# A change to a kernel

A Trainium2 kernel in Tile. Each change is traced through the code before it is run; then its result is given, and at the end why.

## The inputs

From the reference program:

~~~python
D_MODEL = 1024
BATCH = 1
SEQ = 256
DEPTH = 2
N_MIXERS = 2
N_SSM_LAYERS = (DEPTH + 1) // 2
N_ATTN_LAYERS = DEPTH // 2
SSM_WIDTH = D_MODEL
SSM_GROUP = 16
SSM_GROUPS = SSM_WIDTH // SSM_GROUP
SSM_STATE = 64
DT_MIN = 1e-3
DT_MAX = 1e-1
HEAD_DIM = 128
N_HEADS = D_MODEL // HEAD_DIM
ATTN_WIDTH = N_HEADS * HEAD_DIM
ROT_DIM = HEAD_DIM // 4
ROPE_THETA = 500000.0
MOBA_BLOCK = 256
MOBA_TOPK = 3
Q_CHUNK = 128
NORM_EPS = 1e-6
kernel_name = "hybrid_s5_moba_interleaved"
_drawn_inputs = setup_inputs
def setup_inputs(seed: int = 0) -> dict:
    key = jax.random.key(seed)
    ks = jax.random.split(key, 20)
    f32 = jnp.float32
    na, nb = N_SSM_LAYERS, N_ATTN_LAYERS
    G, P, C = SSM_GROUPS, SSM_STATE, SSM_GROUP
    x = jax.random.normal(ks[0], (BATCH, SEQ, D_MODEL), f32)
    norm_g = 1.0 + 0.02 * jax.random.normal(ks[1], (DEPTH, D_MODEL), f32)
    ssm_w_in = jax.random.normal(ks[2], (na, D_MODEL, 2 * SSM_WIDTH), f32) * D_MODEL ** -0.5
    ssm_a_re = -0.5 + 0.01 * jax.random.normal(ks[3], (na, G, P), f32)
    ssm_a_im = (jnp.pi * jnp.arange(P, dtype=f32))[None, None, :] + 0.01 * jax.random.normal(ks[4], (na, G, P), f32)
    ssm_log_dt = jax.random.uniform(ks[5], (na, G), f32, minval=float(np.log(DT_MIN)), maxval=float(np.log(DT_MAX)))
    ssm_b_re = jax.random.normal(ks[6], (na, G, P, C), f32) * (2 * C) ** -0.5
    ssm_b_im = jax.random.normal(ks[7], (na, G, P, C), f32) * (2 * C) ** -0.5
    ssm_c_re = jax.random.normal(ks[8], (na, G, C, P), f32) * P ** -0.5
    ssm_c_im = jax.random.normal(ks[9], (na, G, C, P), f32) * P ** -0.5
    ssm_d = jax.random.normal(ks[10], (na, SSM_WIDTH), f32)
    ssm_w_glu = jax.random.normal(ks[11], (na, SSM_WIDTH, SSM_WIDTH), f32) * SSM_WIDTH ** -0.5
    ssm_b_glu = 0.01 * jax.random.normal(ks[12], (na, SSM_WIDTH), f32)
    ssm_w_out = jax.random.normal(ks[13], (na, SSM_WIDTH, D_MODEL), f32) * SSM_WIDTH ** -0.5
    attn_w_in = jax.random.normal(ks[14], (nb, D_MODEL, 4 * ATTN_WIDTH), f32) * D_MODEL ** -0.5
    attn_q_gain = 1.0 + 0.02 * jax.random.normal(ks[15], (nb, HEAD_DIM), f32)
    attn_k_gain = 1.0 + 0.02 * jax.random.normal(ks[16], (nb, HEAD_DIM), f32)
    attn_w_out = jax.random.normal(ks[17], (nb, ATTN_WIDTH, D_MODEL), f32) * ATTN_WIDTH ** -0.5
    return {"x": x, "norm_g": norm_g, "ssm_w_in": ssm_w_in, "ssm_a_re": ssm_a_re,
            "ssm_a_im": ssm_a_im, "ssm_log_dt": ssm_log_dt, "ssm_b_re": ssm_b_re,
            "ssm_b_im": ssm_b_im, "ssm_c_re": ssm_c_re, "ssm_c_im": ssm_c_im,
            "ssm_d": ssm_d, "ssm_w_glu": ssm_w_glu, "ssm_b_glu": ssm_b_glu,
            "ssm_w_out": ssm_w_out, "attn_w_in": attn_w_in, "attn_q_gain": attn_q_gain,
            "attn_k_gain": attn_k_gain, "attn_w_out": attn_w_out}
def setup_inputs(seed=0):
    import zlib
    import numpy as np
    out = dict(_drawn_inputs(seed))
    spreads = {}
    factors = {'norm_g': 7.234,
     'ssm_a_re': 8.0,
     'ssm_a_im': 3.15,
     'ssm_log_dt': 3.205,
     'ssm_b_re': 4.369,
     'ssm_b_im': 4.462,
     'ssm_c_re': 4.43,
     'ssm_c_im': 4.402,
     'ssm_b_glu': 8.0,
     'attn_q_gain': 8.0,
     'attn_k_gain': 8.0}
    for name, (base, spread) in spreads.items():
        noise = np.random.default_rng([zlib.crc32(name.encode()), seed]).standard_normal(out[name].shape)
        drawn = base * np.exp(spread * noise) if base else spread * noise
        out[name] = __import__('jax').numpy.asarray(drawn.astype(out[name].dtype))
    for name, factor in factors.items():
        out[name] = (out[name] * factor).astype(out[name].dtype)
    return out
~~~

## The kernel

This version passes the check below. Parts that the changes do not touch are left out, as marked.

~~~python
# ... lines 1 to 5 stand in the diff
from concourse import mybir
from concourse._compat import with_exitstack
import concourse._compat as _compat
def _warn_once_fixed(msg, *args, **kwargs):
    pass
_compat.warn_once_per_call_stack = _warn_once_fixed
_compat.log.warn_once_per_call_stack = _warn_once_fixed
F = mybir.dt.float32
FR = mybir.dt.float32r
I32 = mybir.dt.int32
# ... lines 16 to 18 left out
D = 1024
S = 256
NG, NC, NP = 64, 16, 64
T = 4
M = S // T
H = 8
HD = 128
# ... lines 26 to 30 left out
C_N = 536
def constants():
    c = np.zeros((128, C_N), np.float32)
    c[:, C_ID:C_ID + 128] = np.eye(128)
    for g in range(NG):
        fq, j = divmod(g, 32)
        jp, j2 = divmod(j, 2)
# ... lines 38 to 44 left out
    for i in range(2):
        pos = (128 * i + np.arange(128)).astype(np.float32)
        ang = (pos[:, None] * inv[None, :]).astype(np.float64)
        co, si = np.cos(ang), np.sin(ang)
        o = C_CS + 64 * i
        c[:, o:o + 64] = np.concatenate([co, co, -si, si], axis=1)
    c[:, C_I16:C_I16 + 16] = np.arange(128)[:, None] % 32 == 16 + np.arange(16)[None, :]
# ... lines 52 to 64 stand in the diff
        e.tensor_tensor(out=o, in0=a, in1=b, op=op)
    def stt(e, o, a, s, b, op0, op1):
        e.scalar_tensor_tensor(o, a, s, b, op0=op0, op1=op1)
    def ts(e, o, a, s1, s2=None, op0=MUL, op1=None):
        if op1 is None:
            e.tensor_scalar(o, a, s1, None, op0=op0)
        else:
            e.tensor_scalar(o, a, s1, s2, op0=op0, op1=op1)
    def act(o, i, f=AF.Copy, **k):
        A.activation(o, i, f, **k)
# ... lines 75 to 85 stand in the diff
        plan.append(ap(w, k * 128 * width + col0, [[width, 128], [1, 1024]]))
    def plan_n(w, width, col0):
        plan.append(ap(w, col0, [[width, 128], [128 * width, 8], [1, 128]]))
# ... lines 89 to 99 left out
    for c in (0, 2, 4, 1, 3, 5):
        for k in range(4):
            plan_cols(w_in2, 4 * D, 512 * c, k)
    for n in range(8):
        plan_n(w_in2, 4 * D, 3 * D + 128 * n)
# ... lines 105 to 116 stand in the diff
                dst = dst.rearrange("p (k n) -> p k n", k=src.ap[1][1])
# ... lines 118 to 201 stand in the diff
        p = p4[:, S * (k % 4):S * (k % 4) + S]
        for i in range(2):
            PE.transpose(p[:, 128 * i:128 * i + 128], x8[:, i, 128 * k:128 * k + 128], ident)
# ... lines 205 to 210 left out
    for c in range(2):
        for i in range(2):
            A.activation(junk[:, 0:512], x8[:, i, 512 * c:512 * c + 512], AF.Square,
                         accum_out=ss4[:, 2 * i + c:2 * i + c + 1])
# ... lines 215 to 225 stand in the diff
        v = t[:, o:o + n]
        if len(dims) == 2:
# ... lines 228 to 231 left out
    lx, n1, n2, r1, r2, p1, dt, th, num, den, dn, iv, nr = (cut(sa, 64 * q, 64) for q in range(13))
# ... lines 233 to 236 left out
    ts(V, n2, n1, MAGIC, op0=SUB)
# ... lines 238 to 258 left out
    act(ar, an2, AF.Sin, scale=TWO_PI)
# ... lines 260 to 278 left out
    ax = small([128, 2, 4, 64])
    tt(V, ax[:, :, 3], fu, bc(iv[:, None, :], [128, 2, 64]), MUL)
    m1, m2 = cut(sb, 512, 2, 3, 64), cut(sx, 0, 2, 3, 64)
    for ri, m in ((0, m1), (1, m2)):
# ... lines 283 to 290 stand in the diff
            p = wide()
            pv = p.rearrange("p (c i) -> p c i", c=16)
            for c in range(16):
                PE.transpose(pv[:, c], bn[:, r:r + 2, :, c].rearrange("p r q -> p (r q)"), perm)
            act(d, pv.rearrange("p c i -> p i c"), AF.Copy, scale=(1.0 if r == 0 else sgn))
    def c_turn():
        for d, r in ((cst_, 0), (csw, 1)):
            p = wide()
            for b in range(8):
                PE.transpose(p[:, 128 * b:128 * b + 128], cn[:, b, r:r + 2].rearrange("p r q -> p (r q)"), ident)
            pv = p.rearrange("p (f jp j c) -> p jp f j c", f=2, j=2, c=16)
# ... lines 302 to 308 stand in the diff
        sh = [128, 16, 4, 16]
        t1, t2, X[b] = tmp("t1", 2), tmp("t2", 2), tmp("X", 3)
        v = lambda t: t.rearrange("p (i s c) -> p i s c", i=16, s=4)
        aw = lambda ri: bc(ax[:, ri, :, i].rearrange("p s i -> p i s")[:, :, :, None], sh)
        tt(V, v(t1), aw(0), bc(bst[:, i][:, :, None, :], sh), MUL)
# ... lines 314 to 320 stand in the diff
                o = 512 * h + 128 * q
                PE.transpose(p[:, 128 * q:128 * q + 128], X[b][:, o:o + 128], ident)
            act(XT[b][:, 4 * h:4 * h + 4].rearrange("p a b -> p (a b)"), p)
# ... lines 324 to 326 left out
    def u_step(hf, k):
        if k == 0:
            UA[hf] = [uz(), uz()]
        if k % 2 == 0:
# ... lines 331 to 342 stand in the diff
            if s % 2:
                act(o, i, AF.Copy, scale=rum[:, s:s + 1])
            else:
                ts(V, o, i, rum[:, s:s + 1])
        for b in range(2):
            p = acc()
            for q in range(4):
                j = 8 * b + 2 * q
# ... lines 351 to 357 stand in the diff
    t4 = small([128, 32])
    def rotations(q):
        x = slice(8 * q, 8 * q + 8)
# ... lines 361 to 371 stand in the diff
    for h in range(2):
        ln = slice(64 * h, 64 * h + 64)
        act(t4[ln], tau[ln].rearrange("p (x j) -> p x j", j=2)[:, :, h], AF.Copy, scale=4.0)
        act(a4[ln], mg[ln, 0].rearrange("p (x j) -> p x j", j=2)[:, :, h])
    def y_table(b):
        i = slice(16 * b, 16 * b + 16)
        sh = [128, 16, 4, 16]
        t1, t2 = tmp("t1", 2), tmp("t2", 2)
        v = lambda t: t.rearrange("p (i s c) -> p i s c", i=16, s=4)
        aw = lambda ri: bc(apw[:, ri, :, i].rearrange("p s i -> p i s")[:, :, :, None], sh)
        tt(V, v(t1), aw(0), bc(cst_[:, i][:, :, None, :], sh), MUL)
        tt(G, v(t2), aw(1), bc(csw[:, i][:, :, None, :], sh), MUL)
        act(Y[:, i, 0], cst_[:, i])
        tt(V, Y[:, i, 4:0:-1], v(t1), v(t2), SUB)
# ... lines 386 to 392 stand in the diff
                    xv = X[b].rearrange("p (i x) -> p i x", i=16)
                    PE.matmul(p[32 * ct:32 * ct + 32, 64 * jl:64 * jl + 64], xv[:, i, 32:64],
                              Y[:, 16 * b + i, 0:4].rearrange("p k c -> p (k c)"), start=True, stop=True)
        pv = p[:, 0:256].rearrange("p (j k) -> p j k", j=4)
        x = slice(4 * b, 4 * b + 4)
        act(KS[:, x, 16:64], pv[:, :, 16:64])
        tt(V, KS[:, x, 0:16], pv[:, :, 0:16], dm[:, x], ADD)
    vts = {}
    def ssm_in(b):
        p = wide()
# ... lines 403 to 408 stand in the diff
                        rows = slice(64 * j2, 64 * j2 + 64)
                        PE.matmul(p[rows, o:o + 64], XT[b][rows, 2 * jl + f, 64 * r:64 * r + 64],
                                  U[rows, 4 * b + jl, 64 * f:64 * f + 64], start=True, stop=True)
        vts[b] = p
    PSTS = {}
    pbuf = [tmp(f"P{i}") for i in range(2)]
    def rotate(b):
# ... lines 416 to 422 stand in the diff
        sh = [128, 2, 512]
        v = lambda t: t.rearrange("p (r x) -> p r x", r=2)
        q = v(vts[b])
        t1, t2, t3 = tmp("t1", 2), tmp("t2", 2), tmp("t3")
        tt(V, v(t1), q, bc(ec[:, None, :], sh), MUL)
        tt(V, v(t2), q[:, ::-1], bc(es[:, None, :], sh), MUL)
        tt(V, v(t1)[:, 0], v(t1)[:, 0], v(t2)[:, 0], ADD)
        tt(V, v(t1)[:, 1], v(t1)[:, 1], v(t2)[:, 1], SUB)
        for ri in range(2):
            V.tensor_tensor_scan(v(t2)[:, ri], d0, v(t1)[:, ri], 0.0, op0=MUL, op1=ADD)
        tt(V, v(t1), v(t2), bc(ec[:, None, :], sh), MUL)
        tt(G, v(t3), v(t2)[:, ::-1], bc(es[:, None, :], sh), MUL)
        pb = pbuf[b % 2]
# ... lines 436 to 445 stand in the diff
    def ssm_out(b):
        p = wide()
        for j2 in range(2):
# ... lines 449 to 455 stand in the diff
                            lt, rt = U[rows, jp, 64 * f:64 * f + 64], W[rows, 2 * jp + f]
                        else:
# ... lines 458 to 464 stand in the diff
        for t in range(4):
            PE.transpose(q[:, 128 * t:128 * t + 128], ys[:, t].rearrange("p j c -> p (j c)"), ident)
        for f in range(2):
            n = 4 * f + b
            act(yT[:, n].rearrange("p (m t) -> p t m", t=4),
                q.rearrange("p (t f m) -> p t f m", t=4, f=2)[:, :, f], AF.Gelu_apprx_tanh)
    for t in pbuf:
        G.memset(t.rearrange("p (g m) -> p g m", m=M)[:, :, 0:1], 0.0)
    def w_table(hf):
        Wv = W.rearrange("p (jp f) x -> p jp f x", f=2)
        jp = slice(8 * hf, 8 * hf + 8)
        for s in range(4):
# ... lines 477 to 485 stand in the diff
            load_to(8 + n + AHEAD)
            for k in range(8):
                PE.matmul(p[:, S * (n % 2):S * (n % 2) + S], raw[8 + n][:, 128 * k:128 * k + 128], xT[:, k],
# ... lines 489 to 570 stand in the diff
        split_to(16 + n + 2)
        hi, lo = whl[16 + n]
# ... lines 573 to 587 stand in the diff
        gts[n] = (gh, gl)
    def out_step(n, base, accs):
        split_to(base + n + 2)
        hi, lo = whl[base + n]
# ... lines 592 to 602 left out
    def to_lanes(src, hi, lo, gains, ks):
        for k in ks:
            p = acc()
            for i in range(2):
                PE.transpose(p[:, 128 * i:128 * i + 128], src[:, i, 128 * k:128 * k + 128], ident)
# ... lines 608 to 637 stand in the diff
            cs = cst[:, C_CS + 64 * i:C_CS + 64 * i + 64]
            tt(V, rt[:, r, i, 0], cs[:, 0:32], g, MUL)
# ... lines 640 to 648 stand in the diff
            if k % 2 == 0:
                split_to(base + k // 2 + 2)
            hi, lo = whl[base + k // 2]
            cs = slice((k % 2) * 512, (k % 2) * 512 + 512)
            for i in range(2):
                t = slice(128 * i, 128 * i + 128)
                mm3(ps[i], (hh[:, k, t], hl[:, k, t]), (hi[:, cs], lo[:, cs]), k == 0, k == 7)
        return ps
# ... lines 657 to 663 stand in the diff
            ms = small_t([128, 4])
# ... lines 665 to 671 stand in the diff
            tt(V, ra, n[:, :, 0:32], bc(rt[:, r, i, 0][:, None, :], sh), MUL)
            sh2 = [128, 4, 2, 16]
# ... lines 674 to 678 left out
            for h in range(4):
                PE.transpose(p[:, 128 * h:128 * h + 128], n[:, h], ident)
            act(dst[:, 4 * half:4 * half + 4, 128 * i:128 * i + 128],
                p[:, 0:512].rearrange("p (h t) -> p h t", h=4), AF.Copy, scale=gcol[:, r:r + 1])
# ... lines 683 to 695 stand in the diff
        mx = small_t([128, 2])
        V.tensor_reduce(mx[:, 0:1], s[:, 0], axis=mybir.AxisListType.X, op=MAX)
        V.tensor_reduce(mx[:, 1:2], s[:, 1:3].rearrange("p b k -> p (b k)"), axis=mybir.AxisListType.X, op=MAX)
        nm = small_t([128, 2])
        ts(V, nm, mx, -HD ** -0.5)
        sm = small_t([128, 2])
# ... lines 702 to 704 left out
        V.reciprocal(iv_, sm)
        ts(V, s[:, 0], s[:, 0], iv_[:, 0:1])
        ts(V, s[:, 1:3], s[:, 1:3], iv_[:, 1:2])
# ... lines 708 to 714 stand in the diff
        PE.matmul(o, VV[:, 0, hs], pt_[:, 0:256], start=True, stop=False)
        PE.matmul(o[:, 128:256], VV[:, 1, hs], pt_[:, 256:384], start=False, stop=True)
        act(OT[:, h], o)
    for half in range(2):
        for r, dst in ((0, QT), (1, KT)):
# ... lines 720 to 726 left out
    for n in range(8):
        p = acc()
        split_to(56 + n + 2)
        hi, lo = whl[56 + n]
# ... lines 731 to 739 stand in the diff
    for n in range(8):
        out_step(n, 64, oa)
    for i in range(2):
# ... lines 743 to 749 stand in the diff
def kernel(**inputs):
    import concourse.bacc as _bacc
    from concourse.bass_utils import run_bass_kernel_spmd as _run
    nc = _bacc.Bacc("TRN2", target_bir_lowering=False, num_devices=1)
    arrays, args = {}, []
    for name in _INS:
        a = np.ascontiguousarray(inputs[name])
        arrays[f"in_{name}_dram"] = a
        args.append(nc.dram_tensor(f"in_{name}_dram", a.shape, mybir.dt.from_np(a.dtype), kind="ExternalInput").ap())
    c = constants()
    arrays["consts_dram"] = c
    args.append(nc.dram_tensor("consts_dram", c.shape, F, kind="ExternalInput").ap())
    args.append(nc.dram_tensor("out_0_dram", (1, S, D), F, kind="ExternalOutput").ap())
# ... lines 763 to 766 left out
~~~

## The check

Each version is built for the chip and then run in the instruction-level simulator with its race detector on. The run must end, and the outputs must be finite and agree with the reference within bounds. A version can fail by a data race, a semaphore race, a deadlock, NaN or inf, wrong values, a read of memory that it has not written, or a refusal by the build. The simulator fills memory that was never written with NaN and refuses most reads of bytes that still belong to an earlier tile. Tile gives a tile its slot at its first write; tiles of one tag take their slots in the order in which the code first writes them, while other ready work may be reordered; a deadlock over slots is found when the kernel is built.

## Change 1, to the kernel above

~~~diff
--- before.py
+++ after.py
@@ -1,5 +1,5 @@
 import math
-from contextlib import ExitStack
+from contextlib import ExitStack, contextmanager
 import numpy as np
 import concourse.bass as bass
 import concourse.tile as tile
@@ -52,13 +52,208 @@
     c[:64, C_SG], c[64:, C_SG] = -1.0, 1.0
     c[:64, C_SG + 1], c[64:, C_SG + 1] = 1.0, -1.0
     return c
+class Op:
+    __slots__ = ("eng", "calls", "cost", "deps", "nbytes", "i", "kind")
+class Program:
+    MARK = {"PE": 0, "DVE": 1, "ACT": 2, "POOL": 3, "SP": 4}
+    ISSUE = {"SP": 520, "ACT": 650, "POOL": 1050}
+    def __init__(self, sbuf, psum, paper):
+        self.sbuf, self.psum, self.paper = sbuf, psum, paper
+        self.ops, self.seen, self.banks = [], {}, {}
+        self.turn, self.sizes, self.stand, self.last, self.prev, self.users, self.got = {}, {}, {}, {}, {}, {}, {}
+        self.open, self.gone = None, set()
+    def tile(self, shape, dt=F, name=None, bufs=1, psum=False):
+        n = int(np.prod(shape[1:]))
+        k = self.turn.get(name, 0)
+        self.turn[name] = k + 1
+        slot = f"{name}_{k % bufs}"
+        size = self.sizes.setdefault(name, n)
+        assert n <= size, (name, n, size)
+        t = self.paper.dram_tensor(f"{slot}_as_{k}", (128, size), dt).ap()
+        self.stand[t.tensor.name] = (slot, dt, size, psum)
+        self.last[t.tensor.name] = self.prev.get(slot)
+        self.prev[slot] = t.tensor.name
+        self.users[t.tensor.name] = []
+        t = t[:shape[0], :n]
+        if len(shape) > 2:
+            d = [f"d{j}" for j in range(len(shape) - 1)]
+            t = t.rearrange(f"p ({' '.join(d)}) -> p {' '.join(d)}", **{d[j]: shape[j + 1] for j in range(1, len(d))})
+        return t
+    def real(self, x):
+        if not hasattr(x, "tensor") or x.tensor.name not in self.stand:
+            return x
+        name = x.tensor.name
+        if name not in self.got:
+            slot, dt, size, psum = self.stand[name]
+            self.got[name] = (self.psum if psum else self.sbuf).tile([128, size], dt, name=slot)
+        t = self.got[name]
+        y = bass.AP(tensor=t.tensor, offset=x.offset, ap=[list(d) for d in x.ap])
+        return y if y.dtype == x.dtype else y.bitcast(x.dtype)
+    def engine(self, handle, name):
+        prog = self
+        class Handle:
+            def __getattr__(self, method):
+                return lambda *a, **k: prog.add(handle, name, method, a, k)
+        return Handle()
+    @staticmethod
+    def region(x):
+        row = int(np.prod(x.tensor.shape[1:]))
+        p, f = divmod(int(x.offset), row)
+        idx = np.zeros(1, np.int64) + f
+        for step, n in list(x.ap)[1:]:
+            if step:
+                idx = (idx[:, None] + step * np.arange(n)[None, :]).ravel()
+        bits = np.zeros(row, np.uint8)
+        bits[idx] = 1
+        return x.tensor.name, p, p + x.ap[0][1], int.from_bytes(np.packbits(bits).tobytes(), "big")
+    def add(self, handle, eng, method, a, k):
+        aps = [x for x in a if hasattr(x, "tensor")] + [v for q, v in k.items() if hasattr(v, "tensor") and q not in ("out", "accum_out")]
+        outs = [k[q] for q in ("out", "accum_out") if q in k]
+        if "out" not in k:
+            outs.append(aps.pop(0))
+        onchip = lambda x: x.tensor.name in self.stand
+        n = lambda x: int(np.prod(x.shape[1:]))
+        out = outs[-1]
+        psum = any(onchip(x) and self.stand[x.tensor.name][3] for x in aps + outs)
+        dma = method == "dma_start"
+        if dma:
+            cost = self.ISSUE[eng]
+        elif eng == "PE":
+            if method == "transpose":
+                cost = 107 * aps[0].shape[0] / 128
+            else:
+                m, c = n(aps[0]), n(aps[1])
+                if aps[0].dtype == FR:
+                    cost = 2 + max(c, 256) / 2.4
+                else:
+                    cost = (4 * max(c, m) / 2.4 + (55 if m < 128 else 2)) * m / 128
+                    if m == 32:
+                        cost = 47
+        elif eng == "DVE":
+            two = method in ("tensor_tensor", "scalar_tensor_tensor", "tensor_tensor_scan", "tensor_reduce") or psum
+            cost = (70 if not psum else 125) + n(aps[0] if method == "tensor_reduce" else out) * (6.4 if method == "reciprocal" else 1.04 if two else 0.53)
+        elif eng == "ACT":
+            cost = 95 + 0.83 * n(aps[0]) + (60 if len(aps) > 1 else 0)
+        else:
+            cost = 60 + n(out) * (2.0 if method != "memset" else 0.85)
+        if self.open is None:
+            op = Op()
+            op.eng, op.calls, op.cost, op.deps, op.i = eng, [], 0, {}, len(self.ops)
+            op.nbytes, op.kind = 0, eng + ("q" if dma else "")
+            self.ops.append(op)
+            if self.open is not False and self.grouping:
+                self.open = op
+        else:
+            op = self.open
+        op.calls.append((handle, method, a, k))
+        op.cost += cost
+        if dma:
+            run = out.ap[-1][1] if len(aps[0].ap) > 1 else 1
+            run = min(aps[0].ap[-1][1], out.ap[-1][1]) if aps[0].ap[-1][0] == 1 else 1
+            op.nbytes = int(np.prod(out.shape)) * 4 * (1 if run * 4 >= 512 else 2)
+        for x, w in [(x, False) for x in aps] + [(x, True) for x in outs]:
+            if not onchip(x):
+                continue
+            name, p0, p1, bits = self.region(x)
+            assert name not in self.gone, name
+            if self.last[name]:
+                self.gone.add(self.last[name])
+                for j in self.users[self.last[name]]:
+                    op.deps.setdefault(j, 1)
+            self.users[name].append(op.i)
+            log = self.seen.setdefault(name, [])
+            keep = []
+            for e in log:
+                j, w1, q0, q1, b1 = e
+                hit = (w or w1) and q0 < p1 and p0 < q1 and (bits & b1)
+                if hit and j != op.i:
+                    op.deps[j] = max(op.deps.get(j, 0), 1 + (w1 and not w) + (w1 and w))
+                if not (w and p0 <= q0 and q1 <= p1 and (b1 & ~bits) == 0 and j != op.i):
+                    keep.append(e)
+            keep.append((op.i, w, p0, p1, bits))
+            self.seen[name] = keep
+            if self.stand[name][3]:
+                for bank in range(self.stand[name][2] // 512):
+                    if not (bits >> (self.stand[name][2] - 512 * bank - 512)) & ((1 << 512) - 1):
+                        continue
+                    j = self.banks.get((name, bank), op.i)
+                    if j != op.i:
+                        op.deps[j] = max(op.deps.get(j, 0), 0 if eng == "PE" else 2)
+                    if eng == "PE" and w:
+                        self.banks[name, bank] = op.i
+    grouping = False
+    @contextmanager
+    def group(self):
+        self.grouping, self.open = True, None
+        yield
+        self.grouping, self.open = False, None
+    def lag(self, a, b, kind):
+        if a.nbytes:
+            return 1100
+        if a.eng == b.eng:
+            return 0 if kind < 2 or a.eng == "PE" else LAG_SAME.get(a.eng, 60)
+        return LAG.get((a.eng, b.eng), 100)
+    def order(self):
+        ops = self.ops
+        succ = [[] for _ in ops]
+        for o in ops:
+            for j, kind in o.deps.items():
+                succ[j].append((o.i, self.lag(ops[j], o, kind)))
+        way = [0.0] * len(ops)
+        for o in reversed(ops):
+            own = o.cost + (1000 + o.nbytes / 360 if o.nbytes else 0)
+            way[o.i] = own + max([lg + way[j] for j, lg in succ[o.i]], default=0)
+        left = [len(o.deps) for o in ops]
+        ready = [0.0] * len(ops)
+        free = {e: 0.0 for e in self.MARK}
+        wait = {e: [] for e in self.MARK}
+        for o in ops:
+            if not left[o.i]:
+                wait[o.eng].append(o.i)
+        dma, start = 0.0, [0.0] * len(ops)
+        done = 0
+        while done < len(ops):
+            best = None
+            for e, w in wait.items():
+                if not w:
+                    continue
+                t = max(free[e], min(ready[i] for i in w))
+                i = max((i for i in w if ready[i] <= t), key=lambda i: (way[i], -i))
+                if best is None or t < best[0]:
+                    best = (t, e, i)
+            t, e, i = best
+            o = ops[i]
+            wait[e].remove(i)
+            start[i] = t
+            free[e] = end = t + o.cost
+            if o.nbytes:
+                dma = max(dma, end + 600) + o.nbytes / 360
+                end = dma
+            for j, lg in succ[i]:
+                ready[j] = max(ready[j], end + lg)
+                left[j] -= 1
+                if not left[j]:
+                    wait[ops[j].eng].append(j)
+            done += 1
+        self.start, self.way = start, way
+        return sorted(ops, key=lambda o: (start[o.i], o.i))
+    def emit(self):
+        for o in self.order():
+            for handle, method, a, k in o.calls:
+                getattr(handle, method)(*map(self.real, a), **{q: self.real(v) for q, v in k.items()})
+LAG_SAME = {"DVE": 60, "ACT": 60, "POOL": 60}
+LAG = {}
 @with_exitstack
 def body(ctx: ExitStack, tc: tile.TileContext, x, norm_g, w_in1, a_re, a_im, log_dt, b_re, b_im,
          c_re, c_im, d_skip, w_glu, b_glu, w_out1, w_in2, q_gain, k_gain, w_out2, consts, out):
     nc = tc.nc
-    V, A, G, PE = nc.vector, nc.scalar, nc.gpsimd, nc.tensor
-    P = ctx.enter_context(tc.tile_pool(name="persist", bufs=1))
-    PS = ctx.enter_context(tc.tile_pool(name="psum", bufs=1, space=bass.MemoryType.PSUM))
+    ctx.enter_context(tc.manual_schedule())
+    prog = Program(ctx.enter_context(tc.tile_pool(name="sb", bufs=1)),
+                   ctx.enter_context(tc.tile_pool(name="psum", bufs=1, space=bass.MemoryType.PSUM)),
+                   type(nc)("TRN2", target_bir_lowering=False, num_devices=1))
+    V, A, G = prog.engine(nc.vector, "DVE"), prog.engine(nc.scalar, "ACT"), prog.engine(nc.gpsimd, "POOL")
+    PE, SP = prog.engine(nc.tensor, "PE"), prog.engine(nc.sync, "SP")
+    tile_ = prog.tile
     def ap(t, off, dims):
         return bass.AP(tensor=t.tensor, offset=t.offset + off, ap=[list(d) for d in dims])
     def tt(e, o, a, b, op):
@@ -75,11 +270,11 @@
     def bc(a, shape):
         return a.to_broadcast(shape)
     def acc():
-        return PS.tile([128, 512], F, name="acc", bufs=2)
+        return tile_([128, 512], F, name="acc", bufs=2, psum=True)
     def uz():
-        return PS.tile([128, 512], F, name="uz", bufs=2)
+        return tile_([128, 512], F, name="uz", bufs=2, psum=True)
     def wide():
-        return PS.tile([128, 1024], F, name="wide", bufs=2)
+        return tile_([128, 1024], F, name="wide", bufs=2, psum=True)
     plan = []
     raw, whl = {}, {}
     def plan_rows(w, width, col0, k):
@@ -105,12 +300,12 @@
     for k in range(8):
         plan_rows(w_out2, D, 0, k)
     state = {"load": 0, "split": 16}
-    AHEAD = 5
+    AHEAD = 4
     def load_to(n):
         while state["load"] < min(n, len(plan)):
             i = state["load"]
             state["load"] += 1
-            raw[i] = P.tile([128, 1024], F, name="wr", bufs=AHEAD)
+            raw[i] = tile_([128, 1024], F, name="wr", bufs=AHEAD)
             src = plan[i]
             dst = raw[i]
             if len(src.ap) == 3:
@@ -118,84 +313,85 @@
             elif len(src.ap) == 4:
                 dst = dst.rearrange("p (k f n) -> p k f n", k=2, f=2)
                 for k in range(2):
-                    nc.sync.dma_start(dst[:, k], src[:, k])
+                    SP.dma_start(dst[:, k], src[:, k])
                 continue
-            nc.sync.dma_start(dst, src)
+            SP.dma_start(dst, src)
     def split_to(n):
         while state["split"] < min(n, len(plan)):
             i = state["split"]
             state["split"] += 1
             load_to(i + 1)
-            hi = P.tile([128, 1024], FR, name="X", bufs=3)
-            lo = P.tile([128, 1024], FR, name="xp", bufs=3)
+            hi = tile_([128, 1024], FR, name="X", bufs=3)
+            lo = tile_([128, 1024], FR, name="xp", bufs=3)
             act(hi, raw[i])
             tt(V, lo, raw[i], hi.bitcast(F), SUB)
             whl[i] = (hi, lo)
             load_to(i + AHEAD)
     def mm3(o, lt, rt, start, stop):
         (lh, ll), (rh, rl) = lt, rt
-        PE.matmul(o, lh, rh, start=start, stop=False)
-        PE.matmul(o, lh, rl, start=False, stop=False)
-        PE.matmul(o, ll, rh, start=False, stop=stop)
+        with prog.group():
+            PE.matmul(o, lh, rh, start=start, stop=False)
+            PE.matmul(o, lh, rl, start=False, stop=False)
+            PE.matmul(o, ll, rh, start=False, stop=stop)
     _n = [0]
     def tmp(n, bufs=1):
-        return P.tile([128, 1024], F, name=n, bufs=bufs)
-    def small(shape, dt=F, pool=None):
+        return tile_([128, 1024], F, name=n, bufs=bufs)
+    def small(shape, dt=F):
         _n[0] += 1
-        return (pool or P).tile(shape, dt, name=f"s{_n[0]}")
-    cst = P.tile([128, C_N], F, name="cst")
-    nc.scalar.dma_start(cst, consts)
-    mhalf = P.tile([128, 1], F, name="mhalf")
+        return tile_(shape, dt, name=f"s{_n[0]}")
+    cst = tile_([128, C_N], F, name="cst")
+    A.dma_start(cst, consts)
+    mhalf = tile_([128, 1], F, name="mhalf")
     G.memset(mhalf, -0.5)
-    act(small([128, 1]), mhalf, AF.Sin)
-    x8 = P.tile([128, 2, D], F, name="EC")
+    act(small([128, 1]), mhalf, AF.Silu)
+    x8 = tile_([128, 2, D], F, name="EC")
     for c in range(2):
         for i in range(2):
-            nc.sync.dma_start(x8[:, i, 512 * c:512 * c + 512], ap(x, i * 128 * D + 512 * c, [[D, 128], [1, 512]]))
-    nat = P.tile([128, 5120], F, name="Y")
+            SP.dma_start(x8[:, i, 512 * c:512 * c + 512], ap(x, i * 128 * D + 512 * c, [[D, 128], [1, 512]]))
+    nat = tile_([128, 5120], F, name="Y")
     an = nat[:64, 4608:4864].rearrange("p (r d q) -> p r d q", r=2, d=2)
     ldn = nat[:64, 4864:4865]
     vn = nat[:24, 4866:4994]
-    nc.scalar.dma_start(ldn, ap(log_dt, 0, [[1, 64], [1, 1]]))
+    A.dma_start(ldn, ap(log_dt, 0, [[1, 64], [1, 1]]))
     for r, w in enumerate((a_re, a_im)):
-        nc.scalar.dma_start(an[:, r], ap(w, 0, [[64, 64], [0, 2], [1, 64]]))
-    nc.gpsimd.dma_start(vn[:16], ap(norm_g, 0, [[128, 16], [1, 128]]))
-    nc.gpsimd.dma_start(vn[16:24], ap(b_glu, 0, [[128, 8], [1, 128]]))
+        A.dma_start(an[:, r], ap(w, 0, [[64, 64], [0, 2], [1, 64]]))
+    G.dma_start(vn[:16], ap(norm_g, 0, [[128, 16], [1, 128]]))
+    G.dma_start(vn[16:24], ap(b_glu, 0, [[128, 8], [1, 128]]))
     dk = small([128, 16])
     G.memset(dk, 0.0)
     for ct in range(4):
         j2, f = divmod(ct, 2)
-        nc.gpsimd.dma_start(dk[32 * ct + 16:32 * ct + 32], ap(d_skip, 512 * f + 16 * j2, [[1, 16], [32, 16]]))
+        G.dma_start(dk[32 * ct + 16:32 * ct + 32], ap(d_skip, 512 * f + 16 * j2, [[1, 16], [32, 16]]))
     load_to(1)
     bn = nat[:64, 0:3072].rearrange("p (r q c) -> p r q c", r=3, c=16)
     cn = nat[:, 3072:4608].rearrange("p (b r q) -> p b r q", b=8, r=3)
     for r, w in enumerate((b_re, b_im, b_re)):
-        nc.sync.dma_start(bn[:, r].rearrange("p q c -> p (q c)"), ap(w, 0, [[1024, 64], [1, 1024]]))
+        SP.dma_start(bn[:, r].rearrange("p q c -> p (q c)"), ap(w, 0, [[1024, 64], [1, 1024]]))
         if r < 2:
             load_to(2 + r)
     load_to(4)
     for r, w in enumerate((c_re, c_im, c_re)):
-        nc.sync.dma_start(cn[:, :, r], ap(w, 0, [[64, 128], [8192, 8], [1, 64]]))
+        SP.dma_start(cn[:, :, r], ap(w, 0, [[64, 128], [8192, 8], [1, 64]]))
     ident = cst[:, C_ID:C_ID + 128]
     perm = cst[:64, C_PM:C_PM + 64]
     mask = cst[:, C_MK:C_MK + 128]
     sgn, nsgn = cst[:, C_SG:C_SG + 1], cst[:, C_SG + 1:C_SG + 2]
-    def rstd(ss, n, pool):
+    def rstd(ss, n):
         w = ss.shape[-1]
-        ms = small([128, w], pool=pool)
+        ms = small([128, w])
         ts(V, ms, ss, 1.0 / n, EPS, MUL, ADD)
-        r = small([128, w], pool=pool)
+        r = small([128, w])
         G.tensor_tensor(out=r, in0=ms, in1=bc(mhalf, [128, w]), op=OP.pow)
         return r
     pt = acc()
     pv0 = acc()
     PE.transpose(pv0[:, 0:24], vn, ident[:24, :24])
-    vec = P.tile([128, 24], F, name="vec")
+    vec = tile_([128, 24], F, name="vec")
     V.tensor_copy(vec, pv0[:, 0:24])
     PE.transpose(pt[:, 128:192], bc(ldn, [64, 128]), perm)
     for r in range(2):
         PE.transpose(pt[:, 64 * r:64 * r + 64], an[:, r].rearrange("p d q -> p (d q)"), perm)
-    xT = P.tile([128, 8, S], F, name="xT")
+    xT = tile_([128, 8, S], F, name="xT")
     for k in range(8):
         if k % 4 == 0:
             p4 = wide()
@@ -215,11 +411,11 @@
     ssv = ss4.rearrange("p (i c) -> p i c", c=2)
     ss1 = small([128, 2])
     tt(V, ss1, ssv[:, :, 0], ssv[:, :, 1], ADD)
-    rs1 = rstd(ss1, D, P)
+    rs1 = rstd(ss1, D)
     rum = small([128, 4])
     for i in range(2):
         for f in range(2):
-            nc.gpsimd.dma_start(rum[64 * f + 32 * i:64 * f + 32 * i + 32], rs1[:, i:i + 1])
+            G.dma_start(rum[64 * f + 32 * i:64 * f + 32 * i + 32], rs1[:, i:i + 1])
     sa, sb, sx = tmp("t1", 2), tmp("t2", 2), tmp("X", 3)
     def cut(t, o, *dims):
         n = int(np.prod(dims))
@@ -283,8 +479,8 @@
         tt(V, m, apw[:, :, 1:4], bc(ax[:, ri, 3][:, None, None, :], [128, 2, 3, 64]), MUL)
     tt(V, ax[:, 0, 0:3], m1[:, 0], m2[:, 1], SUB)
     tt(V, ax[:, 1, 0:3], m1[:, 1], m2[:, 0], ADD)
-    bt = P.tile([128, 2, 64, 16], F, name="BW")
-    ct_ = P.tile([128, 2, 64, 16], F, name="yT")
+    bt = tile_([128, 2, 64, 16], F, name="BW")
+    ct_ = tile_([128, 2, 64, 16], F, name="yT")
     bst, bsw, cst_, csw = bt[:, 0], bt[:, 1], ct_[:, 0], ct_[:, 1]
     def b_turn():
         for d, r in ((bst, 0), (bsw, 1)):
@@ -302,7 +498,7 @@
             dv = d.rearrange("p (jp f j) c -> p jp f (j c)", f=2, j=2)
             for f in range(2):
                 act(dv[:, :, f], pv[:, :, f].rearrange("p jp j c -> p jp (j c)"), AF.Copy, scale=(nsgn if r == 0 else 1.0))
-    XT, KS = {}, P.tile([128, 16, 64], F, name="Ks")
+    XT, KS = {}, tile_([128, 16, 64], F, name="Ks")
     X = {}
     def x_table(b):
         i = slice(16 * b, 16 * b + 16)
@@ -314,7 +510,7 @@
         tt(G, v(t2), aw(1), bc(bsw[:, i][:, :, None, :], sh), MUL)
         tt(V, X[b], t1, t2, ADD)
     def x_turn(b):
-        XT[b] = P.tile([128, 8, 128], F, name="xp", bufs=3)
+        XT[b] = tile_([128, 8, 128], F, name="xp", bufs=3)
         for h in range(2):
             p = acc()
             for q in range(4):
@@ -331,12 +527,13 @@
             load_to(4 * hf + k // 2 + AHEAD)
         w = raw[4 * hf + k // 2].rearrange("p (k f n) -> p k f n", k=2, f=2)[:, k % 2]
         for s in range(4):
+          with prog.group():
             for f in range(2):
                 PE.matmul(UA[hf][s // 2][64 * f:64 * f + 64, 256 * (s % 2):256 * (s % 2) + 256],
                           xT[:, k, s:S:4], w[:, f], start=(k == 0 and s % 2 == 0), stop=(k == 7 and s % 2 == 1))
-    U = P.tile([128, 16, 128], F, name="U2")
+    U = tile_([128, 16, 128], F, name="U2")
     def u_turn(hf):
-        um = P.tile([128, 16, 4, 16], F, name="um", bufs=2)
+        um = tile_([128, 16, 4, 16], F, name="um")
         for s in range(4):
             o = um[:, :, s]
             i = UA[hf][s // 2][:, 256 * (s % 2):256 * (s % 2) + 256].rearrange("p (j c) -> p j c", c=16)
@@ -351,7 +548,7 @@
                 PE.transpose(p[:, 128 * q:128 * q + 128], um[:, j:j + 2].rearrange("p j s c -> p (j s c)"), ident)
             jp = 8 * hf + 4 * b
             act(U[:, jp:jp + 4].rearrange("p a b -> p (a b)"), p)
-    EC, ES = (P.tile([128, 32, M], F, name=n) for n in ("EC", "ES"))
+    EC, ES = (tile_([128, 32, M], F, name=n) for n in ("EC", "ES"))
     a4 = small([128, 32])
     quarter = small([128, 1])
     G.memset(quarter, TWO_PI / 4)
@@ -361,11 +558,11 @@
         sh = [128, 8, M]
         mv = cst[:, C_M:C_M + M]
         tt(G, ES[:, x], bc(t4[:, x][:, :, None], sh), bc(mv[:, None, :], sh), MUL)
-        turn = P.tile([128, 8, M], I32, name="ys", bufs=2)
+        turn = tile_([128, 8, M], I32, name="ys", bufs=2)
         act(turn, ES[:, x], AF.Copy, bias=0.25)
         tt(V, EC[:, x], ES[:, x], turn, SUB)
         act(EC[:, x], EC[:, x], AF.Sin, scale=TWO_PI, bias=quarter)
-        turn = P.tile([128, 8, M], I32, name="ys", bufs=2)
+        turn = tile_([128, 8, M], I32, name="ys", bufs=2)
         act(turn, ES[:, x], AF.Copy)
         tt(V, ES[:, x], ES[:, x], turn, SUB)
         act(ES[:, x], ES[:, x], AF.Sin, scale=TWO_PI)
@@ -386,7 +583,8 @@
     def k_table(b):
         p = acc()
         for jl in range(4):
-            for f in range(2):
+            with prog.group():
+              for f in range(2):
                 for j2 in range(2):
                     i = jl * 4 + f * 2 + j2
                     ct = 2 * j2 + f
@@ -403,6 +601,7 @@
         for ri in range(2):
             for jl in range(4):
                 for f in range(2):
+                  with prog.group():
                     for j2 in range(2):
                         r = (ri + j2) % 2
                         o = 512 * r + (jl * 2 + f) * 64
@@ -416,7 +615,7 @@
         x = slice(512 * b, 512 * b + 512)
         ec = EC.rearrange("p a b -> p (a b)")[:, x]
         es = ES.rearrange("p a b -> p (a b)")[:, x]
-        dz = P.tile([128, 8, M], F, name="D0", bufs=2)
+        dz = tile_([128, 8, M], F, name="D0", bufs=2)
         act(dz, bc(a4[:, 8 * b:8 * b + 8][:, :, None], [128, 8, M]))
         A.activation(dz[:, :, 0:1], dz[:, :, 0:1], AF.Copy, scale=0.0)
         d0 = dz.rearrange("p a b -> p (a b)")
@@ -436,10 +635,10 @@
         m4 = lambda t: t.rearrange("p (r g m) -> p r g m", r=2, m=M)
         tt(V, m4(pb)[:, 0, :, 1:], m4(t1)[:, 0, :, :M - 1], m4(t3)[:, 0, :, :M - 1], SUB)
         tt(V, m4(pb)[:, 1, :, 1:], m4(t1)[:, 1, :, :M - 1], m4(t3)[:, 1, :, :M - 1], ADD)
-        st = P.tile([128, 4, 2, 128], F, name="st", bufs=2)
+        st = tile_([128, 4, 2, 128], F, name="st", bufs=4)
         for j2 in range(2):
             for ri in range(2):
-                nc.sync.dma_start(st[64 * ri:64 * ri + 64, :, j2],
+                SP.dma_start(st[64 * ri:64 * ri + 64, :, j2],
                                   v(pb)[64 * j2:64 * j2 + 64, ri].rearrange("p (a x) -> p a x", a=4))
         PSTS[b] = st
     yT = None
@@ -449,7 +648,8 @@
             rows = slice(64 * j2, 64 * j2 + 64)
             for jl in range(4):
                 jp = 4 * b + jl
-                for part in range(2):
+                with prog.group():
+                  for part in range(2):
                     for f in range(2):
                         o = p[64 * f:64 * f + 64, j2 * 512 + jl * 64:j2 * 512 + jl * 64 + 64]
                         if part == 0:
@@ -458,7 +658,7 @@
                             lt = PSTS[b][:, jl, j2, 64 * f:64 * f + 64]
                             rt = Y[:, jp * 4 + f * 2 + j2, 1:5].rearrange("p k c -> p (k c)")
                         PE.matmul(o, lt, rt, start=(part == 0), stop=(part == 1))
-        ys = P.tile([128, 4, 8, 16], F, name="ys", bufs=2)
+        ys = tile_([128, 4, 8, 16], F, name="ys", bufs=2)
         for j2 in range(2):
             act(ys[:, :, j2::2], p[:, 512 * j2:512 * j2 + 256].rearrange("p (j t c) -> p t j c", j=4, t=4))
         q = acc()
@@ -477,9 +677,9 @@
             for ct in range(4):
                 j2, f = divmod(ct, 2)
                 n = (4 - s) * 16
-                nc.sync.dma_start(Wv[64 * j2 + 16 * s:64 * j2 + 16 * s + 16, jp, f, 16 * s:64],
+                SP.dma_start(Wv[64 * j2 + 16 * s:64 * j2 + 16 * s + 16, jp, f, 16 * s:64],
                                   KS[32 * ct + 16:32 * ct + 32, jp, 0:n])
-    zz = P.tile([128, 8, S], F, name="zz")
+    zz = tile_([128, 8, S], F, name="zz")
     def z_pair(m):
         p = uz()
         for n in (2 * m, 2 * m + 1):
@@ -489,82 +689,54 @@
                           start=(k == 0), stop=(k == 7))
         zv = zz[:, 2 * m:2 * m + 2]
         tt(V, zv, p.rearrange("p (a b) -> p a b", a=2), bc(rrow[:, None, :], [128, 2, S]), MUL)
-        th_ = P.tile([128, 2, S], F, name="D0", bufs=2)
+        th_ = tile_([128, 2, S], F, name="D0", bufs=2)
         act(th_, zv, AF.Tanh, scale=0.5)
         stt(V, zv, th_, 1.0, zv, ADD, MUL)
-    for k in range(4):
-        u_step(0, k)
     b_turn()
-    for k in range(4, 8):
+    for k in range(8):
         u_step(0, k)
     u_turn(0)
-    x_table(0)
-    x_turn(0)
-    rotations(0)
-    ssm_in(0)
+    for k in range(8):
+        u_step(1, k)
+    u_turn(1)
     pr = acc()
     for i in range(2):
         PE.transpose(pr[:, 128 * i:128 * i + 128], bc(rs1[:, i:i + 1], [128, 128]), ident)
-    rrow = P.tile([128, S], F, name="rrow")
+    rrow = tile_([128, S], F, name="rrow")
     act(rrow, pr[:, :S])
-    x_table(1)
-    x_turn(1)
-    rotations(1)
-    for k in range(2):
-        u_step(1, k)
-    ssm_in(1)
-    rotate(0)
     c_turn()
-    Y = P.tile([128, 64, 5, 16], F, name="Y")
-    for k in range(2, 8):
-        u_step(1, k)
-    u_turn(1)
-    x_table(2)
-    rotations(2)
-    x_turn(2)
-    rotate(1)
-    ssm_in(2)
-    y_table(0)
-    k_table(0)
-    x_table(3)
-    rotations(3)
-    x_turn(3)
-    z_pair(0)
-    y_table(1)
-    k_table(1)
-    rotate(2)
-    ssm_in(3)
-    W = P.tile([128, 32, 64], F, name="BW")
-    G.memset(W, 0.0)
-    w_table(0)
-    z_pair(1)
-    y_table(2)
-    k_table(2)
-    rotate(3)
-    y_table(3)
-    k_table(3)
-    w_table(1)
-    yT = P.tile([128, 8, S], F, name="yT")
-    ssm_out(0)
-    ssm_out(1)
-    z_pair(2)
-    ssm_out(2)
-    ssm_out(3)
-    z_pair(3)
-    yh = P.tile([128, 8, S], FR, name="ah")
-    yl = P.tile([128, 8, S], FR, name="al")
+    Y = tile_([128, 64, 5, 16], F, name="Y")
+    for b in range(4):
+        x_table(b)
+        x_turn(b)
+        rotations(b)
+        ssm_in(b)
+        rotate(b)
+        y_table(b)
+        k_table(b)
+        if b == 3:
+            W = tile_([128, 32, 64], F, name="BW")
+            G.memset(W, 0.0)
+        z_pair(b)
+    for h in range(2):
+        w_table(h)
+    yT = tile_([128, 8, S], F, name="yT")
+    for b in range(4):
+        ssm_out(b)
+    yh = tile_([128, 8, S], FR, name="ah")
+    yl = tile_([128, 8, S], FR, name="al")
     for b in range(4):
         for n in (b, 4 + b):
             act(yh[:, n], yT[:, n])
             tt(V, yl[:, n], yT[:, n], yh[:, n].bitcast(F), SUB)
     for n in range(8):
         stt(V, yT[:, n], yT[:, n], 0.25, zz[:, n], MUL, MUL)
-    h1 = P.tile([128, 2, D], F, name="EC")
+    h1 = tile_([128, 2, D], F, name="EC")
     for i in range(2):
-        nc.sync.dma_start(h1[:, i], ap(x, i * 128 * D, [[D, 128], [1, D]]))
+        SP.dma_start(h1[:, i], ap(x, i * 128 * D, [[D, 128], [1, D]]))
     oa = None
     gts = {}
-    hb = P.tile([128, 8], F, name="hb")
+    hb = tile_([128, 8], F, name="hb")
     ts(V, hb, vec[:, 16:24], 0.5)
     def glu_tile(n):
         p = wide()
@@ -573,15 +745,15 @@
         for k in range(8):
             o = slice(128 * k, 128 * k + 128)
             mm3(p[:, :S], (hi[:, o], lo[:, o]), (yh[:, k], yl[:, k]), k == 0, k == 7)
-        tg = P.tile([128, 1024], F, name="st", bufs=2)[:, :S]
+        tg = tile_([128, 1024], F, name="st", bufs=4)[:, :S]
         act(tg, p[:, :S], AF.Tanh, scale=0.5, bias=hb[:, n:n + 1])
         split_gated(n, tg, 1.0, yT[:, n], ADD)
     def split_gated(n, a, s, b, op0):
-        gt = P.tile([128, 1024], F, name="um", bufs=2)[:, :S]
+        gt = tile_([128, 512], F, name="D0", bufs=2)[:, :S]
         stt(V, gt, a, s, b, op0, MUL)
         if n == 0:
-            gts["h"] = P.tile([128, 8, S], FR, name="U2")
-            gts["l"] = P.tile([128, 8, S], FR, name="BW")
+            gts["h"] = tile_([128, 8, S], FR, name="U2")
+            gts["l"] = tile_([128, 8, S], FR, name="BW")
         gh, gl = gts["h"][:, n], gts["l"][:, n]
         act(gh, gt)
         tt(V, gl, gt, gh.bitcast(F), SUB)
@@ -608,30 +780,30 @@
             g = gains[:, k:k + 1]
             act(hi[:, k], p[:, :S], AF.Copy, scale=g)
             stt(V, lo[:, k], p[:, :S], g, hi[:, k].bitcast(F), MUL, SUB)
-    ss2 = P.tile([128, 4], F, name="ss2")
-    jk = P.tile([128, 1024], F, name="P1")[:, :512]
+    ss2 = tile_([128, 4], F, name="ss2")
+    jk = tile_([128, 1024], F, name="P1")[:, :512]
     for i in range(2):
         for c in range(2):
             hv = h1[:, i, 512 * c:512 * c + 512]
             tt(V, hv, oa[2 * i + c], hv, ADD)
             A.activation(jk, hv, AF.Square, accum_out=ss2[:, 2 * i + c:2 * i + c + 1])
-    ssum = P.tile([128, 2], F, name="ssum")
+    ssum = tile_([128, 2], F, name="ssum")
     sv = ss2.rearrange("p (i c) -> p i c", c=2)
     tt(V, ssum, sv[:, :, 0], sv[:, :, 1], ADD)
-    rs2 = rstd(ssum, D, P)
-    hn = P.tile([128, 2, D], F, name="ES")
+    rs2 = rstd(ssum, D)
+    hn = tile_([128, 2, D], F, name="ES")
     for i in range(2):
         act(hn[:, i], h1[:, i], AF.Copy, scale=rs2[:, i:i + 1])
-    hh = P.tile([128, 8, S], FR, name="ah")
-    hl = P.tile([128, 8, S], FR, name="al")
+    hh = tile_([128, 8, S], FR, name="ah")
+    hl = tile_([128, 8, S], FR, name="al")
     to_lanes(hn, hh, hl, vec[:, 8:16], range(8))
-    qkg = P.tile([128, 2, 32], F, name="qkg")
-    gcol = P.tile([128, 2], F, name="gcol")
+    qkg = tile_([128, 2, 32], F, name="qkg")
+    gcol = tile_([128, 2], F, name="gcol")
     for r, g in enumerate((q_gain, k_gain)):
-        nc.sync.dma_start(qkg[:, r], ap(g, 0, [[0, 128], [1, 32]]))
-        nc.sync.dma_start(gcol[:, r:r + 1], ap(g, 0, [[1, 128], [1, 1]]))
+        SP.dma_start(qkg[:, r], ap(g, 0, [[0, 128], [1, 32]]))
+        SP.dma_start(gcol[:, r:r + 1], ap(g, 0, [[1, 128], [1, 1]]))
     G.memset(gcol[0:32], 1.0)
-    rt = P.tile([128, 2, 2, 2, 32], F, name="rt")
+    rt = tile_([128, 2, 2, 2, 32], F, name="rt")
     for r in range(2):
         g = qkg[:, r]
         for i in range(2):
@@ -640,9 +812,9 @@
             gv = g.rearrange("p (a b) -> p a b", a=2)[:, ::-1]
             tt(V, rt[:, r, i, 1].rearrange("p (a b) -> p a b", a=2),
                cs[:, 32:64].rearrange("p (a b) -> p a b", a=2), gv, MUL)
-    QT = P.tile([128, H, S], F, name="yT")
-    KT = P.tile([128, H, S], F, name="zz")
-    VV = P.tile([128, 2, D], F, name="xT")
+    QT = tile_([128, H, S], F, name="yT")
+    KT = tile_([128, H, S], F, name="zz")
+    VV = tile_([128, 2, D], F, name="xT")
     def chunk(ci, base):
         ps = [acc() for _ in range(2)]
         for k in range(8):
@@ -657,7 +829,7 @@
     def qk_chunk(ps, r, half, dst):
         for i in range(2):
             pv = ps[i].rearrange("p (h d) -> p h d", h=4)
-            s2 = P.tile([128, 4, HD], F, name="ys", bufs=2)
+            s2 = tile_([128, 4, HD], F, name="ys", bufs=2)
             act(s2, pv, AF.Square)
             s4 = small_t([128, 4])
             V.tensor_reduce(s4, s2, axis=mybir.AxisListType.X, op=ADD)
@@ -665,7 +837,7 @@
             ts(V, ms, s4, 1.0 / HD, EPS, MUL, ADD)
             rr = small_t([128, 4])
             G.tensor_tensor(out=rr, in0=ms, in1=bc(mhalf, [128, 4]), op=OP.pow)
-            n = P.tile([128, 4, HD], F, name="D0", bufs=2)
+            n = tile_([128, 4, HD], F, name="D0", bufs=2)
             tt(V, n, pv, bc(rr[:, :, None], [128, 4, HD]), MUL)
             sh = [128, 4, 32]
             ra, rb = small_t(sh), small_t(sh)
@@ -683,13 +855,13 @@
     _m = [0]
     def small_t(shape):
         _m[0] += 1
-        return P.tile(shape, F, name="sm" + "_".join(map(str, shape[1:])), bufs=4)
-    OT = P.tile([128, 5120], F, name="Y")[:, :2048].rearrange("p (h s) -> p h s", h=H)
+        return tile_(shape, F, name="sm" + "_".join(map(str, shape[1:])), bufs=4)
+    OT = tile_([128, 5120], F, name="Y")[:, :2048].rearrange("p (h s) -> p h s", h=H)
     def head(h):
         sc = wide()
         PE.matmul(sc[:, 0:128], QT[:, h, 0:128], KT[:, h, 0:128], start=True, stop=True)
         PE.matmul(sc[:, 128:384], QT[:, h, 128:256], KT[:, h], start=True, stop=True)
-        s = P.tile([128, 1024], F, name="t1", bufs=2)[:, :384].rearrange("p (a b) -> p a b", a=3)
+        s = tile_([128, 1024], F, name="t1", bufs=2)[:, :384].rearrange("p (a b) -> p a b", a=3)
         sv = sc[:, 0:384].rearrange("p (b k) -> p b k", b=3)
         tt(V, s[:, 0:3:2], sv[:, 0:3:2], bc(mask[:, None, :], [128, 2, 128]), ADD)
         V.tensor_copy(s[:, 1], sv[:, 1])
@@ -708,7 +880,7 @@
         p = wide()
         for b in range(3):
             PE.transpose(p[:, 128 * b:128 * b + 128], s[:, b], ident)
-        pt_ = P.tile([128, 1024], F, name="t2", bufs=2)[:, :384]
+        pt_ = tile_([128, 1024], F, name="t2", bufs=2)[:, :384]
         act(pt_, p[:, 0:384])
         o = p[:, 512:768]
         hs = slice(128 * h, 128 * h + 128)
@@ -731,9 +903,9 @@
         for k in range(8):
             o = slice(128 * k, 128 * k + 128)
             mm3(p[:, :S], (hi[:, o], lo[:, o]), (hh[:, k], hl[:, k]), k == 0, k == 7)
-        tg = P.tile([128, 1024], F, name="st", bufs=2)[:, :S]
+        tg = tile_([128, 1024], F, name="st", bufs=4)[:, :S]
         act(tg, p[:, :S], AF.Tanh, scale=0.5)
-        z2 = P.tile([128, 1024], F, name="P0")[:, :S]
+        z2 = tile_([128, 1024], F, name="P0")[:, :S]
         stt(V, z2, tg, 1.0, p[:, :S], ADD, MUL)
         split_gated(n, OT[:, n], 0.5, z2, MUL)
     oa = [acc(), acc(), uz(), uz()]
@@ -743,7 +915,8 @@
         for c in range(2):
             hv = h1[:, i, 512 * c:512 * c + 512]
             tt(V, hv, oa[2 * i + c], hv, ADD)
-            (nc.sync if c else nc.scalar).dma_start(ap(out, i * 128 * D + 512 * c, [[D, 128], [1, 512]]), hv)
+            (SP if c else A).dma_start(ap(out, i * 128 * D + 512 * c, [[D, 128], [1, 512]]), hv)
+    prog.emit()
 _INS = ["x", "norm_g", "ssm_w_in", "ssm_a_re", "ssm_a_im", "ssm_log_dt", "ssm_b_re", "ssm_b_im",
         "ssm_c_re", "ssm_c_im", "ssm_d", "ssm_w_glu", "ssm_b_glu", "ssm_w_out",
         "attn_w_in", "attn_q_gain", "attn_k_gain", "attn_w_out"]
~~~

### Trace

1. Hunks in order.
   - Imports: `contextmanager`.
   - New `Op`, `Program`, `LAG_SAME`, `LAG`: a recorder, a list scheduler and an emitter. `body` enters `tc.manual_schedule()` and opens pools `sb` and `psum`; `V, A, G, PE, SP` become recording handles.
   - `acc`, `uz`, `wide`: recorded PSUM tiles, counts unchanged.
   - `AHEAD` 5→4, tag `wr`. DMAs go through `SP`, `A`, `G`. `mm3` becomes one group.
   - Warm-up `Sin`→`Silu`; `rstd` and `small` lose `pool`.
   - Groups in `u_step`, `k_table`, `ssm_in`, `ssm_out`. `um` 2→1, `st` 2→4.
   - The driver sequence is now plain: both `u_step` halves, then for each b the calls `x_table` … `z_pair`.
   - `gt` moves from tag `um` to `D0`, [128,512]. `prog.emit()` is added at the end.

2. SBUF space. Only three counts move: `wr` 5→4 slots of 4096 B is −4096, `um` 2→1 is −4096, `st` 2→4 is +8192. The net is 0 bytes, and `gt` adds no `D0` width because `dz` is [8,64] = 512 already. The total equals the passing version's. PSUM is `acc` 2 + `uz` 2 + `wide` 2×2 = 8 banks, as before.

3. The assertion `n <= size` takes the size of a tag's first tile. `EC`: 2048, 2048, 2048. `Y`: 5120, 64·5·16 = 5120, 5120. `BW`: 2·64·16 = 2048, 32·64 = 2048, 8·256 = 2048. `yT`: 2048 three times. `U2`: 2048, 2048. `ys`: `turn` 512, `ys` 512, `s2` 512. `D0`: 512, `th_` 512, `gt` 512, `n` 512. `st`: 4·2·128 = 1024, `tg` 1024. `xT`/`VV` and `zz`/`KT`: 2048. No later tile is larger than the first.

4. Does the recorder classify operands rightly? Without `out=` the first positional AP is popped as the output; `accum_out` is added as a second output. In `A.activation(junk…, x8…, AF.Square, accum_out=…)` the outputs are `ss4` and `junk`, the input `x8`. `scale=` and `bias=` APs fall into the reads through `k.items()`. In `ts`, an AP `s1` is positional and is read. `memset` leaves no reads, and its cost uses `n(out)`. DRAM operands fail `onchip` and are skipped; the inputs are only read and `out` is written in four disjoint pieces, so that loses nothing.

5. Regions. `region` splits the offset by the row and expands each step; step 0 adds no index, which suits broadcasts. For the reversed write `Y[:, i, 4:0:-1]` the offset is the high end and the step is negative, so the same elements are marked. `real` rebuilds the same offset and dims on a [128,size] tile, whose row equals the stand-in's row, so addresses carry over. `hi.bitcast(F)` is reproduced by `y.bitcast(x.dtype)`; how the class names a bitcast tensor is not printed.

6. Can the log lose a dependency? An old entry is dropped only if the new write covers its partitions and bits; `w` is true, so that entry also gave `hit` and an edge to the new op. Later users reach it through the new writer. A partial write keeps the old entry. No edge is lost.

7. Slot generations. A new tile depends on every user of `self.last[name]`, and touching the old tile again asserts. An allocated but never touched tile would break the chain; none appears in the printed code. The recorded order must therefore never return to an evicted tile.
   - `wr`, 4 slots: `u_step(0,2)` calls `load_to(5)`, so load 4 evicts raw[0], used at k=0,1. `u_step(1,0)` calls `load_to(8)`; load 7 evicts raw[3], used at k=6,7. `z_pair` at n=0: `load_to(12)` evicts raw[7], finished. n=7: `load_to(19)`; load 18 evicts raw[14], used at n=6. `split_to` at i=16: `load_to(20)` evicts raw[15], finished; in general load i+3 evicts i−1.
   - `X`, 3 slots: `sx`, X[0], X[1], then X[2] on `sx` (last used for `m2`), X[3] on X[0], after `k_table(0)`.
   - `xp`: XT[3] takes XT[0]'s slot after `ssm_in(0)`.
   - `st`: four `rotate` calls precede any `ssm_out`, so four live tiles; four slots.
   - `um`: `u_turn(0)` ends before `u_turn(1)`.
   - `sm2` holds `mx, nm, sm` and, as its use suggests, `iv_`: at most four, with four slots.

8. The single-slot handovers. `W` on `BW` is allocated after `x_table(3)`, the last reader of `bst`/`bsw`. `Y` follows `c_turn`, the last reader of `nat`. `yT` follows `y_table(3)`, the last reader of `cst_`. `EC` follows the transposes and squares of `x8`; `h1` follows `rotate(3)`. `hn` on `ES` follows `rotate(3)`. `VV` on `xT` follows `z_pair(3)`. `gts` on `U2` and `BW` follow `ssm_out(3)`. None returns.

9. Data in the new order. `ssm_in(b)` reads U at 4b..4b+3, both `u_turn`s done. `rotate(b)` reads EC columns 512b..512b+511, written by `rotations(b)` rows 8b..8b+7. `k_table(b)` reads Y 16b..16b+15 written by `y_table(b)`. `w_table(1)` reads KS jp 8..15, written by `k_table(2)` and `(3)`, after `G.memset(W, 0.0)`. `rrow` is set before the first `z_pair`. Every read has its write recorded first.

10. Accumulation after reordering. The Trainium skill's PSUM page says `first_mm` clears the bits of the whole bank on the written quadrants. In `u_step`, only s=0 and s=2 at k=0 start; could s=1 be emitted ahead of s=0? `self.banks[name, bank]` makes each PE write depend on the previous one to that bank, disjoint columns included, so recorded order stands. In `z_pair`, n odd starts in the bank where n even has finished its eight steps, by the same chain. `ssm_out` keeps part 0 and part 1 of one `jl` together in one group. Readers also depend on the bank's last PE write. The shift `size − 512·bank − 512` matches the most-significant-first bits.

11. Row tiles. `ssm_in` with j2=0 and j2=1 uses different row tiles, but outputs go to partitions 64·j2, different quadrants. `ssm_out` puts j2 in bank j2. Reordering across `wide` tiles reaches other banks. The PSUM page's collision rule between row tiles of one tiling mode is per bank × quadrant, which these avoid.

12. Is the emitted order topological? `ready[j]` is at least `end + lg`, with positive cost and no negative lag, so a successor starts strictly later than its predecessor. Sorting by `(start, i)` keeps that. All edges point from lower to higher index, because an open group is always the newest op, so the scheduler cannot run dry. In-order queues fed in one common topological order cannot wait in a ring, and a slot's next tile comes after all its old users.

13. Does manual ordering still get semaphores? The code writes no wait or increment anywhere, so all of them are Tile's. What `manual_schedule` keeps is not printed; its name covers order, and Tile's dependency tracking sees every emitted access on real tiles. This stays the main unseen element.

14. `Silu` writes a scratch tile that nothing reads, with input −0.5 written by `memset`; the ScalarE page lists `Silu`. Dropping `pool` leaves no printed caller that passes it. Whether hidden lines still name `P` cannot be seen, but the diff shows every altered line.

15. Weighing. No step leaves a failure. The riskiest new access is the four-slot `wr` ring fed by a reordered DMA stream; it closes at `for j in self.users[self.last[name]]: op.deps.setdefault(j, 1)`, with the same-bank chain in `self.banks` guarding accumulation. The remainder is builder behaviour under manual ordering. The forecast is a pass.

Verdict before the run: it passes the check (chance of passing: 79 in 100).

### Result

The version passed the check.

## Why change 1 passed

A near version deadlocked:

~~~text
DeadlockException: Deadlock detected!
Tile st_0_865 (needed by I-866, InstDMACopy from kernel.py::237) is waiting for a slot of tag 'st_0' (without tag= or offset=, a tile's tag is its name) of pool 'sb' (bufs=1); all of that tag's slots are held by st_0_574.
If the tiles on a line above must be live at the same time, raise bufs= for their tag or give some of them another tag.
  line 958, in kernel: with tile.TileContext(nc) as tc:
~~~

From that version to this one (the hunks that bear on the fault; 7 others are left out):

~~~diff
--- before.py
+++ after.py
@@ -156,5 +156,7 @@
                 continue
             name, p0, p1, bits = self.region(x)
+            assert name not in self.gone, name
             if self.last[name]:
+                self.gone.add(self.last[name])
                 for j in self.users[self.last[name]]:
                     op.deps.setdefault(j, 1)
@@ -630,5 +636,5 @@
         tt(V, m4(pb)[:, 0, :, 1:], m4(t1)[:, 0, :, :M - 1], m4(t3)[:, 0, :, :M - 1], SUB)
         tt(V, m4(pb)[:, 1, :, 1:], m4(t1)[:, 1, :, :M - 1], m4(t3)[:, 1, :, :M - 1], ADD)
-        st = tile_([128, 4, 2, 128], F, name="st", bufs=2)
+        st = tile_([128, 4, 2, 128], F, name="st", bufs=4)
         for j2 in range(2):
             for ri in range(2):
@@ -702,48 +705,23 @@
     rrow = tile_([128, S], F, name="rrow")
     act(rrow, pr[:, :S])
-    x_table(1)
-    x_turn(1)
-    rotations(1)
-    for k in range(2):
-        u_step(1, k)
-    ssm_in(1)
-    rotate(0)
     c_turn()
     Y = tile_([128, 64, 5, 16], F, name="Y")
-    for k in range(2, 8):
-        u_step(1, k)
-    u_turn(1)
-    x_table(2)
-    rotations(2)
-    x_turn(2)
-    rotate(1)
-    ssm_in(2)
-    y_table(0)
-    k_table(0)
-    x_table(3)
-    rotations(3)
-    x_turn(3)
-    z_pair(0)
-    y_table(1)
-    k_table(1)
-    rotate(2)
-    ssm_in(3)
-    W = tile_([128, 32, 64], F, name="BW")
-    G.memset(W, 0.0)
-    w_table(0)
-    z_pair(1)
-    y_table(2)
-    k_table(2)
-    rotate(3)
-    y_table(3)
-    k_table(3)
-    w_table(1)
+    for b in range(4):
+        x_table(b)
+        x_turn(b)
+        rotations(b)
+        ssm_in(b)
+        rotate(b)
+        y_table(b)
+        k_table(b)
+        if b == 3:
+            W = tile_([128, 32, 64], F, name="BW")
+            G.memset(W, 0.0)
+        z_pair(b)
+    for h in range(2):
+        w_table(h)
     yT = tile_([128, 8, S], F, name="yT")
-    ssm_out(0)
-    ssm_out(1)
-    z_pair(2)
-    ssm_out(2)
-    ssm_out(3)
-    z_pair(3)
+    for b in range(4):
+        ssm_out(b)
     yh = tile_([128, 8, S], FR, name="ah")
     yl = tile_([128, 8, S], FR, name="al")
~~~

The place that could most easily have broken is the `st` ring. `rotate(b)` fills `PSTS[b]`, and `ssm_out(b)` reads it only after all four rotates, so four `st` tiles live together. `st = tile_([128, 4, 2, 128], F, name="st", bufs=4)` gives each a slot.

The near version had `bufs=2` and also recorded `rotate(2)` before `ssm_out(0)`. The recorder takes `k % bufs`, so b=0 and b=2 both became `st_0`. The third tile's DMA depended only on users of the first recorded so far, and nothing put `ssm_out(0)`'s read ahead of it. With order fixed by `tc.manual_schedule()`, the DMA for `st_0_865` waited for `st_0_574`; likely the latter's remaining reader was `ssm_out(0)`, emitted later.

The original kernel has the same two slots and call order. It was likely protected because Tile may move other ready work, so `ssm_out(0)` could go ahead of the waiting DMA.

Rule, from the code and the message: in a fixed order, no use of a tile may be queued behind the first write of its slot's next tile on that write's engine, or depend on that write or on work queued behind it. The added `assert name not in self.gone, name` rejects a recorded return to an evicted tile.

The trace in hindsight. Step 7 decided it: "four `rotate` calls precede any `ssm_out`, so four live tiles; four slots", together with its rule that the recorded order must never return to an evicted tile. Step 15 names the `wr` ring as riskiest; the near run shows `st` was the one that broke.

The recounts hold: space −4096 −4096 +8192 = 0; load 18 evicts raw[14]; load 19 evicts raw[15].

Step 7's count for `sm2` guesses at a left-out allocation of `iv_`. Step 5 leaves bitcast naming open, and step 13 what `manual_schedule` keeps. The pass settles, for this build and the simulator, that neither broke the version. No chip run is shown.

To carry over. When a kernel moves from Tile's scheduler to a recorder like this one, which takes `k % bufs` at each `tile` call and rejects a return to an evicted tile, and a tag's tiles are first written in the order of their `tile` calls, count, for each tile of the tag, the tiles of that tag first written from that tile on and before its last use, itself included, and require at least that many slots.
